# A change to a kernel

A Trainium2 kernel in Tile. Each change is traced through the code before it is run; then its result is given, and at the end why.

## The inputs

From the reference program:

~~~python
D_MODEL = 1024
BATCH = 1
SEQ = 512
DEPTH = 2
RW_HEADS = 8
RW_HEAD_DIM = 64
RW_WIDTH = RW_HEADS * RW_HEAD_DIM
RW_DECAY_RANK = 64
RW_ICLR_RANK = 64
RW_GATE_RANK = 128
RW_COLS = 3 * RW_WIDTH + RW_DECAY_RANK + RW_ICLR_RANK + RW_GATE_RANK
RW_GN_EPS = 64e-5
RET_HEADS = 4
RET_QK_DIM = 64
RET_V_DIM = 128
RET_QK_WIDTH = RET_HEADS * RET_QK_DIM
RET_V_WIDTH = RET_HEADS * RET_V_DIM
RET_COLS = 2 * RET_QK_WIDTH + 2 * RET_V_WIDTH
RET_CHUNK = 128
ROPE_BASE = 10000.0
SG_GROUPS = 4
SG_CHUNK = 128
SG_WIDTH = 512
SG_GROUP_DIM = SG_WIDTH // SG_GROUPS
SG_COLS = 2 * SG_WIDTH
N_BRANCH = 3
BRANCH_WIDTH = 512
GATE_COLS = N_BRANCH * D_MODEL
IN_COLS = RW_COLS + RET_COLS + SG_COLS + GATE_COLS
D_FF = 2816
CONV_WIDTH = 3
EPS = 1e-6
kernel_name = "hybrid_rwkv7_retention_sgu_gated_merge"
~~~

The reference program's inputs, by name, type and shape:

~~~text
x: float32 [1, 512, 1024]
norm1_g: float32 [2, 1024]
w_in: float32 [2, 1024, 7424]
rw_mu: float32 [2, 1792]
rw_w0: float32 [2, 512]
rw_w_up: float32 [2, 64, 512]
rw_a0: float32 [2, 512]
rw_a_up: float32 [2, 64, 512]
rw_g_up: float32 [2, 128, 512]
rw_k_k: float32 [2, 512]
rw_k_a: float32 [2, 512]
rw_r_k: float32 [2, 8, 64]
rw_lnx_g: float32 [2, 8, 64]
rw_lnx_b: float32 [2, 8, 64]
sg_ln_g: float32 [2, 512]
sg_ln_b: float32 [2, 512]
sg_w_s: float32 [2, 4, 128, 128]
sg_b: float32 [2, 4, 128]
w_branch: float32 [2, 3, 512, 1024]
w_out: float32 [2, 1024, 1024]
norm2_g: float32 [2, 1024]
ffn_w_up: float32 [2, 1024, 5632]
ffn_conv_w: float32 [2, 3, 5632]
ffn_conv_b: float32 [2, 5632]
ffn_w_down: float32 [2, 2816, 1024]
final_g: float32 [1024]
~~~

## The kernel

This version passes the check below. Parts that the changes do not touch are left out, as marked.

~~~python
import math
from contextlib import ExitStack
import numpy as np
import concourse.bass as bass
from concourse import mybir
F32 = mybir.dt.float32
F32R = mybir.dt.float32r
AF = mybir.ActivationFunctionType
ALU = mybir.AluOpType
AX = mybir.AxisListType
ADD, SUB, MUL, POW, MAX = ALU.add, ALU.subtract, ALU.mult, ALU.pow, ALU.max
L = 2
D = 1024
S = 512
NC = 4
# ... lines 16 to 34 stand in the diff
class Emit:
    def __init__(self, ctx, tc, a):
# ... lines 37 to 50 stand in the diff
        self.cnt += 1
        return f"{s}_{self.cnt}"
    def u(self, shape=(128, 512), dt=F32, n="u"):
        return self.up.tile(list(shape), dt, name=self.nm(n), tag="u")
    def acc(self, shape=(128, 512)):
        return self.pa.tile(list(shape), F32, name=self.nm("acc"), tag="acc")
    def sm(self, shape=(128, 512)):
        return self.ps.tile(list(shape), F32, name=self.nm("sm"), tag="sm")
    def fs(self, shape=(128, 512)):
        return self.pf.tile(list(shape), F32, name=self.nm("fs"), tag="fs")
    def small(self, shape, n="s", bufs=None):
        kw = {} if bufs is None else {"bufs": bufs}
        return self.sp.tile(list(shape), F32, name=self.nm(n), tag=n, **kw)
    def rw(self, shape, n, bufs):
        return self.rwp.tile(list(shape), F32, name=self.nm(n), tag=n, bufs=bufs)
    def r(self, shape=(128, 512), dt=F32, n="r"):
        return self.rg.tile(list(shape), dt, name=self.nm(n), tag="r")
    def wunit(self, src, n=512):
        nc = self.nc
        raw = self.wp.tile([128, 512], F32, name=self.nm("wr"), tag="wr")
        hi = self.wp.tile([128, 512], F32R, name=self.nm("wh"), tag="wh")
        lo = self.wp.tile([128, 512], F32R, name=self.nm("wl"), tag="wl")
# ... lines 73 to 77 left out
    def split(self, src, al=None):
        al = al or self.u
        hi, lo = al(dt=F32R, n="hi"), al(dt=F32R, n="lo")
        self.nc.scalar.copy(hi, src)
        self.nc.vector.tensor_tensor(lo, src, hi, op=SUB)
        return hi, lo
    def mm3(self, ps, w, x, start, stop):
        (wh, wl), (xh, xl) = w, x
        mm = self.nc.tensor.matmul
        mm(ps, wh, xl, start=start, stop=False)
        mm(ps, wh, xh, start=False, stop=False)
        mm(ps, wl, xh, start=False, stop=stop)
# ... lines 90 to 98 left out
    def colF(self, l, idx):
        ps = self.acc()
        self.matF(ps, self.a["wall"][l, idx], self.h)
        return ps
    def blkT(self, l, idx):
        nc = self.nc
        pss = [self.acc((128, 2, 256)), self.acc((128, 2, 256))]
        for q in range(4):
            wh, wl = self.wunit(self.a["wall"][l, idx + q // 2][:, (q % 2) * 512:(q % 2) * 512 + 512])
            for j in range(2):
                k = 2 * q + j
                xh, xl = self.h[k]
                ws = slice(j * 256, j * 256 + 256)
# ... lines 112 to 119 left out
    def norm_add(self, st, xj, gname=None):
        nc, V = self.nc, self.nc.vector
        j = len(st["z"])
        if gname is not None:
            z = self.u(n="z")
            V.tensor_scalar(z, xj, self.p(gname, j), None, op0=MUL)
            st["z"].append(self.split(z))
        else:
            st["z"].append(None)
        sq = self.u(n="sq")
        nc.scalar.activation(sq, xj, AF.Square)
        if st["acc"] is not None:
            V.tensor_tensor(sq, st["acc"], sq, op=ADD)
        st["acc"] = sq
    def norm_new(self):
        return {"z": [], "acc": None}
    def norm_end(self, st):
        nc, V = self.nc, self.nc.vector
        pt = self.sm((128, 4))
        for c in range(NC):
            nc.tensor.matmul(pt[:, c:c + 1], st["acc"][:, c * 128:c * 128 + 128], self.c("ones")[:, 0:1], start=True, stop=True)
        ms = self.small((128, 4), "ms")
# ... lines 142 to 152 stand in the diff
        self.h = st["z"]
    def c(self, n):
        i = list(CC).index(n)
        end = list(CC.values())[i + 1] if i + 1 < len(CC) else NCC
        return self.con[:, CC[n]:end]
    def p(self, n, j):
        return self.pc[:, PC[n] + j:PC[n] + j + 1]
    def run(self):
        nc, tc, a, V = self.nc, self.tc, self.a, self.nc.vector
        self.con = self.cp.tile([128, NCC], F32, name="con")
        self.load_pc(0)
        st = self.norm_new()
        for j in range(8):
            t = self.u(n="x")
# ... lines 167 to 172 stand in the diff
            mg = self.mixer(l)
            st = self.norm_new()
            x = self.wout(l, mg, xd, st)
            self.norm_end(st)
            act = self.ffn_up(l)
            st = self.norm_new()
            x, xd = self.ffn_down(l, act, x, st)
            self.rp.__exit__(None, None, None)
        self.norm_end(st)
        for j in range(8):
            t = self.u(n="o")
            V.scalar_tensor_tensor(t, x[j], self.p("fg", j), self.rsF, op0=MUL, op1=MUL)
            nc.sync.dma_start(a["out"][:, j, :], t)
    def load_pc(self, l):
        self.pc = self.sp.tile([128, NPC], F32, name=self.nm("pc"), tag="pc")
        self.nc.scalar.dma_start(self.pc, self.a["pcols"][l])
# ... lines 189 to 219 stand in the diff
            V.tensor_tensor(p, ps, self.rsF, op=MUL)
            t = self.r(n="rwc")
            A.activation(t, p, AF.Identity, scale=omu[:, m:m + 1])
# ... lines 223 to 241 stand in the diff
            rc.append(col(m))
# ... lines 243 to 267 stand in the diff
                T.matmul(pn[:, c, :], kkn[:, c * 128:c * 128 + 128], self.c("bones2"), start=True, stop=True)
            nn = self.small((128, 4, 2), "nn")
# ... lines 270 to 304 stand in the diff
        cols3(2)
        prep(1)
        cols3(3)
        prep(2)
        gd = col(13)
# ... lines 310 to 372 stand in the diff
            V.tensor_tensor(h8(y), h8(y), s1.unsqueeze(2).to_broadcast([128, 8, 64]), op=SUB)
            sq = self.r(n="ysq")
            A.activation(sq, y, AF.Square)
            s2 = self.small((128, 8), "s2")
            V.tensor_reduce(s2, h8(sq), axis=AX.X, op=ADD)
            V.tensor_scalar(s2, s2, 1.0 / 64, 64e-5, op0=MUL, op1=ADD)
            rs = self.small((128, 8), "rs8")
# ... lines 380 to 452 stand in the diff
        qkF = []
        kd = []
        for blk in range(2):
            pss = self.blkT(l, 14 + 2 * blk)
            tabC, tabS = self.u((128, 4, 128)), self.u((128, 4, 128))
            nc.scalar.dma_start(tabC, a["rot"][:, 2 * blk])
            nc.scalar.dma_start(tabS, a["rot"][:, 2 * blk + 1])
            ro = []
            for hf in range(2):
                s = self.u((128, 2, 256), n="qs")
                for e in range(2):
                    A.activation(s[:, e, :], pss[hf][:, e, :], AF.Identity, scale=rsT[:, 2 * hf + e:2 * hf + e + 1])
                src = s.rearrange("p c (h e d) -> p (c h) e d", e=2, d=32)
# ... lines 466 to 470 left out
                V.tensor_tensor(ov, src, Cc.unsqueeze(2).to_broadcast([128, 8, 2, 32]), op=MUL)
                V.tensor_tensor(b[:, :, 0, :], src[:, :, 1, :], Ss, op=MUL)
                V.tensor_tensor(b[:, :, 1, :], src[:, :, 0, :], Ss, op=MUL)
                V.tensor_tensor(ov[:, :, 0, :], ov[:, :, 0, :], b[:, :, 0, :], op=SUB)
                V.tensor_tensor(ov[:, :, 1, :], ov[:, :, 1, :], b[:, :, 1, :], op=ADD)
                ro.append(o)
                if blk == 1:
                    kk = self.u((128, 2, 256), n="kd")
# ... lines 479 to 481 left out
            fs = []
            for j in range(2):
                pt = self.fs()
# ... lines 485 to 505 left out
        for b in range(2):
            pss = self.blkT(l, 22 + 2 * b)
            row = []
            for hf in range(2):
# ... lines 510 to 512 left out
                th = self.u((128, 2, 256), n="sth")
# ... lines 514 to 519 left out
        for c in range(NC):
            cs = slice(c * 128, c * 128 + 128)
            scs = []
            for e in range(2):
                pS = self.fs((128, 2, 128))
                ks = slice(64 * e, 64 * e + 64)
# ... lines 526 to 528 left out
                V.tensor_tensor(sc, pS, self.c("rmask")[:, 256 * e:256 * e + 256].rearrange("p (h i) -> p h i", i=128), op=MUL)
                scs.append(sc)
            for e in range(2):
                pO = self.fs((128, 2, 128))
                ks = slice(64 * e, 64 * e + 64)
# ... lines 534 to 545 left out
                nc.gpsimd.tensor_tensor(rr, ss, self.c("mhalf")[:, 0:2], op=POW)
# ... lines 547 to 559 left out
                        V.scalar_tensor_tensor(Rn[:, j, :], R[:, j, :], self.c("rdec")[:, j:j + 1], pk[:, j, :], op0=MUL, op1=ADD)
# ... lines 561 to 563 left out
        for h in range(4):
            pt = self.fs()
# ... lines 566 to 568 left out
        self.yret = out
    def sgu(self, l):
        nc, V, A, T, a = self.nc, self.nc.vector, self.nc.scalar, self.nc.tensor, self.a
        vg = [self.u(n="sgv") for _ in range(NC)]
        for b in range(2):
            pss = self.blkT(l, 30 + 2 * b)
            for c in range(NC):
                A.activation(vg[c][:, b * 256:b * 256 + 256], pss[c // 2][:, c % 2, :], AF.Gelu, scale=self.rsT[:, c:c + 1])
            yield
        lg, lb = self.u(), self.u()
        nc.scalar.dma_start(lg, a["sglg"][l:l + 1, :].to_broadcast([128, 512]))
        nc.scalar.dma_start(lb, a["sglb"][l:l + 1, :].to_broadcast([128, 512]))
        for c in range(NC):
            st = self.small((128, 6), "bst")
            V.bn_stats(st, vg[c])
            mv = self.small((128, 2), "bmv")
            V.bn_aggr(mv, st)
            ve = self.small((128, 1), "bve")
            V.tensor_scalar(ve, mv[:, 1:2], 1e-6, None, op0=ADD)
            rs = self.small((128, 1), "brs")
            nc.gpsimd.tensor_tensor(rs, ve, self.c("mhalf")[:, 0:1], op=POW)
            V.tensor_scalar(vg[c], vg[c], mv[:, 0:1], rs[:, 0:1], op0=SUB, op1=MUL)
            V.tensor_tensor(vg[c], vg[c], lg, op=MUL)
            V.tensor_tensor(vg[c], vg[c], lb, op=ADD)
        bs = self.u((128, 4, 128))
# ... lines 594 to 600 stand in the diff
            ug = self.u(n="sgu")
            V.tensor_tensor(ug, pu, self.rsF, op=MUL)
            A.activation(ug, ug, AF.Gelu)
            pm = self.fs((128, 4, 128))
            for c in range(NC):
                T.matmul(pm[:, c, :], vg[c][:, g * 128:g * 128 + 128], ws[:, g, :], start=True, stop=True)
            t = self.u((128, 4, 128), n="sgm")
            V.tensor_tensor(t, pm, bs[:, g, :].unsqueeze(1).to_broadcast([128, 4, 128]), op=ADD)
            t2 = t.rearrange("p c i -> p (c i)")
            V.tensor_tensor(t2, t2, ug, op=MUL)
            out.append(self.split(t2, self.r))
            yield
        self.ysg = out
    def gate(self, l, br):
        out = []
        for m in range(8):
            pg = self.colF(l, 34 + br * 8 + m)
            t = self.u(n="gth")
            self.nc.vector.tensor_tensor(t, pg, self.rsF, op=MUL)
            self.nc.scalar.activation(t, t, AF.Tanh, scale=0.5)
            out.append(t)
        return out
    def merge(self, l, br, y, mg, th=None):
        nc, V = self.nc, self.nc.vector
        out = []
# ... lines 626 to 632 stand in the diff
                t = th[m]
            ps = self.acc()
            self.matF(ps, self.a["wall"][l, 58 + br * 4 + m // 2][:, (m % 2) * 512:(m % 2) * 512 + 512], y)
            V.scalar_tensor_tensor(t, t, 1.0, ps, op0=ADD, op1=MUL)
# ... lines 637 to 643 stand in the diff
        out = []
        for m in range(8):
            xi = self.u(n="xi")
            nc.sync.dma_start(xi, xd[m])
            ps = self.acc()
            self.matF(ps, self.a["wall"][l, 70 + m], mg)
            V.scalar_tensor_tensor(xi, ps, 0.5, xi, op0=MUL, op1=ADD)
            out.append(xi)
            self.norm_add(st, xi, "n2")
# ... lines 653 to 666 stand in the diff
            for j in (i, NFF + i):
                ps = self.acc()
                self.matF(ps, self.a["wall"][l, 78 + 2 * i + (j >= NFF)], self.h)
                u = self.u(n="fu")
                V.tensor_tensor(u, ps, self.rsF, op=MUL)
                t = self.u(n="cv")
                A.activation(t, u, AF.Identity, scale=self.p("cw2", j), bias=self.p("cb", j))
                V.scalar_tensor_tensor(t[:, 1:], u[:, :511], self.p("cw1", j), t[:, 1:], op0=MUL, op1=ADD)
                V.scalar_tensor_tensor(t[:, 2:], u[:, :510], self.p("cw0", j), t[:, 2:], op0=MUL, op1=ADD)
                cs.append(t)
            g, v = cs
            th = self.u(n="fth")
            A.activation(th, g, AF.Tanh, scale=0.5)
            V.scalar_tensor_tensor(th, th, 1.0, g, op0=ADD, op1=MUL)
            V.tensor_tensor(th, th, v, op=MUL)
            hi, lo = at(), at()
            A.copy(hi, th)
            V.tensor_tensor(lo, th, hi, op=SUB)
            act.append((hi, lo))
        return act
    def ffn_down(self, l, act, x, st):
        nc, V = self.nc, self.nc.vector
# ... lines 689 to 691 left out
        for m in range(8):
            ps = self.acc()
            self.matF(ps, self.a["wdn"][l, m], act)
            V.scalar_tensor_tensor(x[m], ps, 0.5, x[m], op0=MUL, op1=ADD)
            out.append(x[m])
            self.norm_add(st, x[m], "n1" if l < L - 1 else None)
            if l < L - 1:
                d = self.dp.tile([128, 512], F32, name=self.nm("xd"))
                nc.gpsimd.dma_start(d, x[m])
                xd.append(d)
        return out, xd
_INV_FREQ = [float.fromhex(s) for s in (
# ... lines 704 to 707 left out
    "0x1.1a71ec0000000p-7 0x1.a3b1680000000p-8 0x1.37d1120000000p-8 0x1.cf56460000000p-9 "
    "0x1.583e260000000p-9 0x1.ff85260000000p-10 0x1.7c0a780000000p-10 0x1.1a5b4a0000000p-10 "
    "0x1.a38fca0000000p-11 0x1.37b8240000000p-11 0x1.cf31380000000p-12 0x1.5822940000000p-12 "
    "0x1.ff5c2c0000000p-13 0x1.7bec160000000p-13 0x1.1a44b60000000p-13 0x1.a36e2e0000000p-14").split()]
def _constants():
    i = np.arange(128)
    con = {}
# ... lines 715 to 727 stand in the diff
    con["rmask"] = rm[:, [0, 2, 1, 3]].reshape(128, 512)
    con["kdec"] = np.exp((127.0 - i[:, None]) * lg[None]) * 0.125
    con["rdec"] = np.exp(128.0 * lg)[2 * np.arange(2)[None] + i[:, None] // 64]
    con["mhalf"] = np.full((128, 32), -0.5)
    c = np.concatenate([con[n] for n in CC], 1).astype(np.float32)
    ang = np.arange(S, dtype=np.float32)[:, None] * np.asarray(_INV_FREQ, np.float32)[None]
    cs = np.stack([np.cos(ang.astype(np.float64)), np.sin(ang.astype(np.float64))], 0)
    qd = np.exp((np.arange(S) % 128 + 1.0)[:, None] * lg[None])
    q = cs[:, :, None, :] * qd[None, :, :, None]
    k = np.repeat(cs[:, :, None, :], 4, 2)
    rot = np.concatenate([q, k], 0).reshape(4, 4, 128, 128).transpose(2, 0, 1, 3)
    return c, np.ascontiguousarray(rot).astype(np.float32)
def _chunks(w):
    K, N = w.shape
# ... lines 742 to 746 left out
def _layout(i):
    wall, wdn, pcols = [], [], []
    for l in range(L):
# ... lines 750 to 753 left out
        for j in range(2):
            parts.append(_tblock(w[:, RWC + 256 * j:RWC + 256 * j + 256]))
        for j in range(2):
            wv = w[:, RWC + 512 + 512 * j:RWC + 1024 + 512 * j].reshape(D, 4, 128)
            for e in range(2):
                parts.append(_tblock(wv[:, [e, e + 2]].reshape(D, 256)))
        parts.append(_chunks(w[:, b:b + 512]))
        for j in range(2):
            parts.append(_tblock(w[:, b + 512 + 256 * j:b + 768 + 256 * j]))
        parts.append(_chunks(w[:, gate0:]))
        for j in range(3):
            parts.append(_chunks(i["w_branch"][l, j]).reshape(4, 2, 128, 512).transpose(0, 2, 1, 3).reshape(4, 128, 1024))
        parts.append(_chunks(i["w_out"][l]))
# ... lines 767 to 773 stand in the diff
        pcols.append(np.concatenate([_cols(c[n]) for n in PC], 1))
    con, rot = _constants()
    return {
# ... lines 777 to 784 stand in the diff
    }
def kernel(**inputs):
    import concourse.bacc as _bacc
    import concourse.tile as _tile
    from concourse.bass_utils import run_bass_kernel_spmd as _run
    arrays = {n: np.ascontiguousarray(v) for n, v in _layout({n: np.asarray(v) for n, v in inputs.items()}).items()}
    nc = _bacc.Bacc("TRN2", target_bir_lowering=False, num_devices=1)
    args = {n: nc.dram_tensor(n, v.shape, F32, kind="ExternalInput").ap() for n, v in arrays.items()}
    args["out"] = nc.dram_tensor("out", (128, 8, S), F32, kind="ExternalOutput").ap()
# ... lines 794 to 797 left out
    return np.ascontiguousarray(y.transpose(1, 0, 2).reshape(D, S).T)[None]
~~~

## The check

Each version is built for the chip and then run in the instruction-level simulator with its race detector on. The run must end, and the outputs must be finite and agree with the reference within bounds. A version can fail by a data race, a semaphore race, a deadlock, NaN or inf, wrong values, a read of memory that it has not written, or a refusal by the build. The simulator fills memory that was never written with NaN and refuses most reads of bytes that still belong to an earlier tile. Tile gives a tile its slot at its first write; tiles of one tag take their slots in the order in which the code first writes them, while other ready work may be reordered; a deadlock over slots is found when the kernel is built.

## Change 1, to the kernel above

~~~diff
--- before.py
+++ after.py
@@ -16,19 +16,18 @@
 NFF = 22
 DFF = 2816
 RWC, RETC, SGC = 1792, 1536, 1024
-NU, NR, NFP = 36, 29, 18
+NU, NR, NFP = 33, 14, 39
 EXP_HALF = math.exp(-0.5)
 PC = {}
 _o = 0
-for _n, _w in (("n1", 8), ("mu", 14), ("kk", 4), ("ka", 4), ("a0", 4), ("rk", 4), ("lg", 4), ("lb", 4),
+for _n, _w in (("n1", 8), ("mu", 14), ("kk", 4), ("ka", 4), ("a0", 4), ("w0", 4), ("rk", 4), ("lg", 4), ("lb", 4),
                ("n2", 8), ("cw0", 44), ("cw1", 44), ("cw2", 44), ("cb", 44), ("fg", 8)):
     PC[_n] = _o
     _o += _w
 NPC = _o
 CC = {}
 _o = 0
-for _n, _w in (("ident", 128), ("mstr", 128), ("mmix", 384), ("tri", 128), ("trx", 128), ("bones", 128),
-               ("ones", 128), ("bones2", 2), ("rmask", 512), ("kdec", 4), ("rdec", 2), ("mhalf", 32)):
+for _n, _w in (("ident", 128), ("gmask", 128), ("le", 128), ("bones", 128), ("ones", 1), ("bones2", 2), ("rmask", 512), ("kdec", 4), ("rdec", 2), ("mhalf", 32)):
     CC[_n] = _o
     _o += _w
 NCC = _o
@@ -37,14 +36,13 @@
         self.tc, self.nc, self.a = tc, tc.nc, a
         tp = lambda n, b, **k: ctx.enter_context(tc.tile_pool(name=n, bufs=b, **k))
         self.cp = tp("cp", 1)
-        self.wp = tp("wp", 4)
+        self.wp = tp("wp", 3)
         self.up = tp("up", NU)
         self.rg = tp("rg", NR)
         self.sp = tp("sp", 2)
         self.pa = tp("pa", 3, space=bass.MemoryType.PSUM)
-        self.ps = tp("ps", 3, space=bass.MemoryType.PSUM)
+        self.ps = tp("ps", 4, space=bass.MemoryType.PSUM)
         self.pf = tp("pf", 1, space=bass.MemoryType.PSUM)
-        self.py = tp("py", 1, space=bass.MemoryType.PSUM)
         self.dp = tp("dp", 1, space=bass.MemoryType.DRAM)
         self.cnt = 0
     def nm(self, s):
@@ -142,11 +140,9 @@
         V.tensor_scalar(ms, pt, 1.0 / D, 1e-6, op0=MUL, op1=ADD)
         rs = self.small((128, 4), "rs")
         nc.gpsimd.tensor_tensor(rs, ms, self.c("mhalf")[:, 0:4], op=POW)
-        dg = self.u((128, 4, 128), n="dg")
+        pb = self.sm()
         for c in range(NC):
-            V.tensor_scalar(dg[:, c, :], self.c("ident"), rs[:, c:c + 1], None, op0=MUL)
-        pb = self.sm()
-        nc.tensor.matmul(pb, self.c("ones"), dg.rearrange("p c t -> p (c t)"), start=True, stop=True)
+            nc.tensor.transpose(pb[:, c * 128:c * 128 + 128], rs[:, c:c + 1].to_broadcast([128, 128]), self.c("ident"))
         rb = self.small((128, 512), "rsF", bufs=1)
         nc.scalar.copy(rb, pb)
         self.rsT, self.rsF = rs, rb
@@ -167,6 +163,11 @@
             nc.sync.dma_start(t, a["xT"][:, j, :])
             self.norm_add(st, t, "n1")
         nc.scalar.dma_start(self.con, a["con"])
+        self.rst = self.cp.tile([128, 512], F32, name="rst")
+        V.memset(self.rst, 1.0)
+        V.memset(self.rst[:, 0:512:64], 0.0)
+        self.bonesR = self.cp.tile([128, 128], F32R, name="bonesR")
+        nc.scalar.copy(self.bonesR, self.c("bones"))
         xd = [a["xT"][:, j, :] for j in range(8)]
         for l in range(L):
             self.norm_end(st)
@@ -189,31 +190,36 @@
     def mixer(self, l):
         with self.tc.tile_pool(name=f"rw{l}", bufs=1) as rp:
             self.rwp = rp
-            yrw = self.rwkv(l)
-            for _ in self.retention(l):
-                pass
-            for _ in self.sgu(l):
-                pass
-            mg = self.merge(l, 1, self.yret, None)
-            mg = self.merge(l, 2, self.ysg, mg)
-            th = self.gate(l, 0)
-            return self.merge(l, 0, yrw, mg, th)
+            st = self.rwkv(l)
+        self.rp = self.tc.tile_pool(name=f"ff{l}", bufs=NFP)
+        self.fp = self.rp.__enter__()
+        yrw = self.rwkv_out(l, *st)
+        for _ in self.retention(l):
+            pass
+        for _ in self.sgu(l):
+            pass
+        mg = self.merge(l, 1, self.yret, None)
+        mg = self.merge(l, 2, self.ysg, mg)
+        th = self.gate(l, 0)
+        return self.merge(l, 0, yrw, mg, th)
+    def f(self, shape=(128, 512), dt=F32, n="a"):
+        return self.fp.tile(list(shape), dt, name=self.nm(n), tag="a")
     def rwkv(self, l):
         nc, V, A, a = self.nc, self.nc.vector, self.nc.scalar, self.a
         T = nc.tensor
-        cols = {}
+        q8 = lambda t: t.rearrange("p (c t) -> p c t", t=64)
+        pcol = lambda n, w: self.pc[:, PC[n]:PC[n] + w]
         omu = self.small((128, 14), "omu")
-        V.tensor_scalar(omu, self.pc[:, PC["mu"]:PC["mu"] + 14], -1.0, 1.0, op0=MUL, op1=ADD)
-        ha0 = self.small((128, 4), "ha0")
-        V.tensor_scalar(ha0, self.pc[:, PC["a0"]:PC["a0"] + 4], 0.5, None, op0=MUL)
+        V.tensor_scalar(omu, pcol("mu", 14), -1.0, 1.0, op0=MUL, op1=ADD)
+        haw = self.small((128, 8), "haw")
+        V.tensor_scalar(haw, pcol("a0", 8), 0.5, None, op0=MUL)
         hka = self.small((128, 4), "hka")
-        V.tensor_scalar(hka, self.pc[:, PC["ka"]:PC["ka"] + 4], 0.5, None, op0=MUL)
+        V.tensor_scalar(hka, pcol("ka", 4), 0.5, None, op0=MUL)
         oka = self.small((128, 4), "oka")
-        V.tensor_scalar(oka, self.pc[:, PC["ka"]:PC["ka"] + 4], -0.5, 1.0, op0=MUL, op1=ADD)
-        wup = self.r((65, 512))
-        nc.scalar.dma_start(wup, a["wup1"][l])
-        aup = self.r()
-        nc.scalar.dma_start(aup[64:128, :], a["aup"][l])
+        V.tensor_scalar(oka, pcol("ka", 4), -0.5, 1.0, op0=MUL, op1=ADD)
+        wua = self.u(n="wua")
+        nc.scalar.dma_start(wua, a["wua"][l])
+        Wh, Wl = self.split(wua)
         def col(m):
             ps = self.colF(l, m)
             p = self.r(n="rwp")
@@ -223,19 +229,10 @@
             V.scalar_tensor_tensor(t[:, 1:], p[:, :511], self.p("mu", m), t[:, 1:], op0=MUL, op1=ADD)
             return t
         wa = col(12)
-        tw = self.r((65, 512), n="tw")
-        V.memset(tw[64:65, :], 1.0)
-        A.activation(tw[0:64, :], wa[0:64, :], AF.Tanh)
-        ldT = []
-        for c in range(NC):
-            ps = self.sm()
-            T.matmul(ps, tw[0:65, c * 128:c * 128 + 128], wup, start=True, stop=True)
-            t = self.r(n="ld")
-            A.activation(t, ps, AF.Tanh, scale=0.5)
-            V.tensor_scalar(t, t, -0.5 * EXP_HALF, -0.5 * EXP_HALF, op0=MUL, op1=ADD)
-            ldT.append(t)
-        MT = self.rwp.tile([128, 32, 128], F32, name=self.nm("MT"))
-        At, Rt, Bt, Kt, Vf, bv, fs = [], [], [], [], [], [], []
+        A.activation(wa[0:64, :], wa[0:64, :], AF.Tanh)
+        Xh, Xl = self.split(wa)
+        G = self.rwp.tile([128, 64, 128], F32, name=self.nm("G"))
+        AR, BK, Vf, bv, fs = [], [], [], [], []
         kc, rc = [], []
         def cols3(m):
             kc.append(col(4 + m))
@@ -243,25 +240,18 @@
             Vf.append(col(8 + m))
         def prep(m):
             k, r, v = kc[m], rc[m], Vf[m]
-            psi, psx = self.sm(), self.sm()
-            for c in range(NC):
-                cs = slice(c * 128, c * 128 + 128)
-                lw = ldT[c][:, m * 128:m * 128 + 128]
-                T.matmul(psi[:, cs], lw, self.c("tri"), start=True, stop=True)
-                T.matmul(psx[:, cs], lw, self.c("trx"), start=True, stop=True)
-            Ein, Eout, Eex = self.r(n="ei"), self.r(n="eo"), self.r(n="ee")
-            A.activation(Ein, psi, AF.Exp)
-            A.activation(Eout, psi, AF.Exp, scale=-1.0)
-            A.activation(Eex, psx, AF.Exp)
-            f = self.small((128, 4), "f", bufs=10)
-            V.reciprocal(f[:, 0:3], Eex[:, 128:512:128])
-            V.tensor_tensor(f[:, 0:3], f[:, 0:3], Ein[:, 127:511:128], op=MUL)
-            fs.append(f)
-            psa = self.sm()
-            T.matmul(psa, aup[64:128, m * 128:m * 128 + 128], wa[64:128, :], start=True, stop=True)
-            tha = self.r(n="tha")
-            A.activation(tha, psa, AF.Tanh, scale=0.5, bias=ha0[:, m:m + 1])
-            kkn = self.r(n="kkn")
+            ms = slice(m * 128, m * 128 + 128)
+            pL, pA = self.sm(), self.sm()
+            for i in range(3):
+                w, x = (Wh, Wh, Wl)[i], (Xl, Xh, Xh)[i]
+                for ks, o in ((slice(64, 128), pA), (slice(0, 64), pL)):
+                    T.matmul(o, w[ks, ms], x[ks, :], start=i == 0, stop=i == 2)
+            ar = self.rw((128, 8, 2, 64), "ar", 4)
+            bk = self.rw((128, 8, 2, 64), "bk", 4)
+            t1, t2, t3 = [self.rw((128, 2, 512), "cs", 3) for _ in range(3)]
+            ld, cm = t1[:, 0, :], t1[:, 1, :]
+            ci, tha = t2[:, 0, :], t2[:, 1, :]
+            kkn = t3[:, 0, :]
             A.activation(kkn, k, AF.Square, scale=self.p("kk", m))
             pn = self.sm((128, 4, 2))
             for c in range(NC):
@@ -270,35 +260,52 @@
             V.tensor_scalar(nn, pn, 1e-24, None, op0=MAX)
             rn = self.small((128, 4, 2), "rn")
             nc.gpsimd.tensor_tensor(rn, nn, self.c("mhalf")[:, 0:8].rearrange("p (a b) -> p a b", b=2), op=POW)
+            A.activation(ld, pL, AF.Tanh, scale=0.5, bias=haw[:, 4 + m:5 + m])
+            V.tensor_scalar(ld, ld, -0.5 * EXP_HALF, -0.5 * EXP_HALF, op0=MUL, op1=ADD)
+            V.tensor_tensor_scan(ci, self.rst, ld, 0.0, op0=MUL, op1=ADD)
+            V.tensor_tensor(q8(cm), q8(ci), q8(ci)[:, :, 31:32].to_broadcast([128, 8, 64]), op=SUB)
+            V.tensor_tensor(ld, cm, ld, op=SUB)
+            Eout, Ein, Eex = ci, cm, ld
+            A.activation(Eout, cm, AF.Exp, scale=-1.0)
+            A.activation(Eex, ld, AF.Exp)
+            A.activation(Ein, cm, AF.Exp)
+            f = self.small((128, 8), "f", bufs=10)
+            V.reciprocal(f[:, 0:7], Eex[:, 64:512:64])
+            V.tensor_tensor(f[:, 0:7], f[:, 0:7], Ein[:, 63:511:64], op=MUL)
+            fs.append(f)
+            A.activation(tha, pA, AF.Tanh, scale=0.5, bias=haw[:, m:m + 1])
             pr = self.sm()
-            rb = self.small((128, 4, 2, 64), "rb", bufs=1)
-            V.tensor_copy(rb, rn.unsqueeze(3).to_broadcast([128, 4, 2, 64]))
-            for c in range(NC):
-                T.matmul(pr[:, c * 128:c * 128 + 128], rb[:, c].rearrange("p a b -> p (a b)"), self.c("ident"), start=True, stop=True)
-            V.scalar_tensor_tensor(kkn, k, self.p("kk", m), pr, op0=MUL, op1=MUL)
-            at, bt, kt, rt = Eex, kkn, Eout, Ein
-            V.scalar_tensor_tensor(at, kkn, -1.0, Eex, op0=MUL, op1=MUL)
-            V.scalar_tensor_tensor(kkn, tha, 1.0, kkn, op0=ADD, op1=MUL)
-            V.scalar_tensor_tensor(bt, kkn, 0.5, Eout, op0=MUL, op1=MUL)
-            pms = [self.sm((128, 4, 128)) for _ in range(2)]
             for c in range(NC):
                 cs = slice(c * 128, c * 128 + 128)
-                for hh in range(2):
-                    ks = slice(64 * hh, 64 * hh + 64)
-                    T.matmul(pms[hh][:, c, :], bt[ks, cs], at[ks, cs], start=True, stop=True)
-            for hh in range(2):
-                u0 = 2 * m + hh
-                V.tensor_tensor(MT[:, u0:32:8, :], pms[hh], self.c("mstr").unsqueeze(1).to_broadcast([128, 4, 128]), op=MUL)
+                T.transpose(pr[:, cs], rn[:, c, 1:2].to_broadcast([128, 128]), self.c("ident"))
+                T.transpose(pr[0:64, cs], rn[:, c, 0:1].to_broadcast([128, 64]), self.c("ident"))
+            V.scalar_tensor_tensor(kkn, k, self.p("kk", m), pr, op0=MUL, op1=MUL)
+            V.scalar_tensor_tensor(ar[:, :, 0, :], q8(kkn), -1.0, q8(Eex), op0=MUL, op1=MUL)
+            V.scalar_tensor_tensor(kkn, tha, 1.0, kkn, op0=ADD, op1=MUL)
+            V.scalar_tensor_tensor(bk[:, :, 0, :], q8(kkn), 0.5, q8(Eout), op0=MUL, op1=MUL)
             V.tensor_scalar(tha, tha, hka[:, m:m + 1], oka[:, m:m + 1], op0=MUL, op1=ADD)
             kp = k
             V.tensor_tensor(kp, k, tha, op=MUL)
-            V.tensor_tensor(kt, kp, Eout, op=MUL)
-            V.tensor_tensor(rt, r, Ein, op=MUL)
+            V.tensor_tensor(bk[:, :, 1, :], q8(kp), q8(Eout), op=MUL)
+            V.tensor_tensor(ar[:, :, 1, :], q8(r), q8(Ein), op=MUL)
+            for g in range(2):
+                pgs = [self.sm((128, 4, 128)) for _ in range(2)]
+                for j in range(4):
+                    c = 4 * g + j
+                    for hh in range(2):
+                        ks = slice(64 * hh, 64 * hh + 64)
+                        T.matmul(pgs[hh][:, j, :], bk[ks, c, :, :].rearrange("p a t -> p (a t)"),
+                                 ar[ks, c, :, :].rearrange("p a t -> p (a t)"), start=True, stop=True)
+                for hh in range(2):
+                    u0 = (2 * m + hh) * 8 + 4 * g
+                    V.tensor_tensor(G[:, u0:u0 + 4, :], pgs[hh], self.c("gmask").unsqueeze(1).to_broadcast([128, 4, 128]), op=MUL)
             V.scalar_tensor_tensor(kp, r, self.p("rk", m), kp, op0=MUL, op1=MUL)
+            kh, kl = self.split(kp, self.r)
             pbn = self.sm()
-            T.matmul(pbn, self.c("bones"), kp, start=True, stop=True)
+            T.matmul(pbn, self.bonesR, kl, start=True, stop=False)
+            T.matmul(pbn, self.bonesR, kh, start=False, stop=True)
             V.tensor_tensor(kp, v, pbn, op=MUL)
-            At.append(at); Rt.append(rt); Bt.append(bt); Kt.append(kt); bv.append(kp)
+            AR.append(ar); BK.append(bk); bv.append(kp)
         cols3(0)
         cols3(1)
         prep(0)
@@ -310,63 +317,61 @@
         prep(3)
         A.activation(gd, gd, AF.Tanh, scale=0.5)
         V.tensor_scalar(gd, gd, 0.5, 0.5, op0=MUL, op1=ADD)
-        self.solve(MT)
+        self.solve(G)
         St = [None] * 4
         yT = []
-        for c in range(NC):
-            cs = slice(c * 128, c * 128 + 128)
-            py = self.py.tile([128, 512], F32, name=self.nm("py"), tag="py")
-            for m in range(4):
-                cst = self.rw((128, 9, 128), "cs", 3)
-                pt = self.sm((128, 3, 128))
-                for i, src in enumerate((Bt[m], Kt[m], Vf[m])):
-                    T.transpose(pt[:, i, :], src[:, cs], self.c("ident"))
-                tt = cst[:, 0:3, :]
-                A.copy(tt, pt)
-                mats = []
-                for hh in range(2):
-                    ks = slice(64 * hh, 64 * hh + 64)
-                    pm = self.sm((128, 3, 128))
-                    T.matmul(pm[:, 0, :], Kt[m][ks, cs], At[m][ks, cs], start=True, stop=True)
-                    T.matmul(pm[:, 1, :], Kt[m][ks, cs], Rt[m][ks, cs], start=True, stop=True)
-                    T.matmul(pm[:, 2, :], Bt[m][ks, cs], Rt[m][ks, cs], start=True, stop=True)
-                    mt = cst[:, 3 + 3 * hh:6 + 3 * hh, :]
-                    V.tensor_tensor(mt, pm, self.c("mmix").rearrange("p (a b) -> p a b", b=128), op=MUL)
-                    mats.append(mt)
-                pxs = self.sm((128, 3, 128))
-                px, pu, pS = pxs[:, 0, :], pxs[:, 1, :], pxs[:, 2, :]
-                if c > 0:
-                    T.matmul(px, At[m][:, cs], St[m], start=True, stop=False, skip_group_check=True)
-                for hh in range(2):
-                    vs = slice(64 * hh, 64 * hh + 64)
-                    T.matmul(px[:, vs], mats[hh][:, 0, :], tt[:, 2, vs], start=c == 0, stop=True, skip_group_check=True)
-                X = self.rw((128, 128), "X", 3)
-                A.copy(X, px)
-                for hh in range(2):
-                    vs = slice(64 * hh, 64 * hh + 64)
-                    T.matmul(pu[:, vs], MT[:, c * 8 + 2 * m + hh, :], X[:, vs], start=True, stop=True)
-                Uu = self.rw((128, 128), "U", 3)
-                A.copy(Uu, pu)
-                ms = slice(m * 128, m * 128 + 128)
-                if c > 0:
-                    T.matmul(py[:, ms], Rt[m][:, cs], St[m], start=True, stop=False, skip_group_check=True)
-                for hh in range(2):
-                    vs = slice(64 * hh, 64 * hh + 64)
-                    o = py[:, m * 128 + 64 * hh:m * 128 + 64 * hh + 64]
-                    T.matmul(o, mats[hh][:, 1, :], tt[:, 2, vs], start=c == 0, stop=False, skip_group_check=True)
-                    T.matmul(o, mats[hh][:, 2, :], Uu[:, vs], start=False, stop=True, skip_group_check=True)
-                if c < NC - 1:
-                    T.matmul(pS, tt[:, 0, :], Uu, start=True, stop=False)
-                    T.matmul(pS, tt[:, 1, :], tt[:, 2, :], start=False, stop=True)
-                    Sn = self.rw((128, 128), "S", 6)
-                    fcol = fs[m][:, c:c + 1]
-                    V.scalar_tensor_tensor(Sn, pS, fcol, self.c("bones"), op0=MUL, op1=MUL)
-                    if c > 0:
-                        V.scalar_tensor_tensor(Sn, St[m], fcol, Sn, op0=MUL, op1=ADD)
-                    St[m] = Sn
+        for c in range(8):
+            if c % 2 == 0:
+                y = self.r(n="y")
+            yr = slice(64 * (c % 2), 64 * (c % 2) + 64)
+            for mp in range(2):
+                pt = self.sm((128, 2, 2, 128))
+                w = self.rw((128, 3, 2, 128), "cs", 3)
+                BKT, VU, X = w[:, 0], w[:, 1], w[0:64, 2]
+                for i in range(2):
+                    m = 2 * mp + i
+                    if c == 0:
+                        T.matmul(pt[64:128, 1, i, :], Vf[m][:, 0:64], self.c("ident"), start=True, stop=True)
+                    else:
+                        T.transpose(pt[:, 1, i, :], Vf[m][:, c * 64 - 64:c * 64 + 64], self.c("ident"))
+                for i in range(2):
+                    m = 2 * mp + i
+                    T.transpose(pt[:, 0, i, :], BK[m][:, c, :, :].rearrange("p a t -> p (a t)"), self.c("ident"))
+                A.copy(VU[64:128], pt[64:128, 1])
+                A.copy(BKT, pt[:, 0])
+                for i in range(2):
+                    m = 2 * mp + i
+                    P = self.sm((128, 4, 128))
+                    hv = [slice(64 * hh, 64 * hh + 64) for hh in range(2)]
+                    gu = [(2 * m + hh) * 8 + c for hh in range(2)]
+                    z = c == 0
+                    if not z:
+                        T.matmul(P[:, 0, :], AR[m][:, c, :, :].rearrange("p a t -> p (a t)"), St[m], start=True, stop=False, skip_group_check=True)
+                    for hh in range(2):
+                        T.matmul(P[0:64, 0, hv[hh]], G[64:128, gu[hh], 0:64], VU[64:128, i, hv[hh]], start=z, stop=True, skip_group_check=True)
+                    A.copy(X[:, i, :], P[0:64, 0, :])
+                    for hh in range(2):
+                        T.matmul(P[0:64, 1, hv[hh]], G[0:64, gu[hh], 0:64], X[:, i, hv[hh]], start=z, stop=True, skip_group_check=True)
+                    A.copy(VU[0:64, i, :], P[0:64, 1, :])
+                    if c < 7:
+                        for hh in range(2):
+                            T.matmul(P[hv[hh], 2, 0:64], BKT[:, i, hv[hh]], VU[:, i, hv[hh]], start=z, stop=True, skip_group_check=True)
+                        Sn = self.rw((128, 128), "S", 5)
+                        fcol = fs[m][:, c:c + 1]
+                        if z:
+                            V.memset(Sn, 0.0)
+                        else:
+                            V.tensor_scalar(Sn, St[m], fcol, None, op0=MUL)
+                        for hh in range(2):
+                            d = Sn[hv[hh], hv[hh]]
+                            V.scalar_tensor_tensor(d, P[hv[hh], 2, 0:64], fcol[hv[hh]], d, op0=MUL, op1=ADD)
+                        St[m] = Sn
+                    for hh in range(2):
+                        T.matmul(P[64:128, 0, hv[hh]], G[:, gu[hh], 64:128], VU[:, i, hv[hh]], start=z, stop=True, skip_group_check=True)
+                    A.copy(y[yr, m * 128:m * 128 + 128], P[64:128, 0, :])
+            if c % 2 == 0:
+                continue
             h8 = lambda t: t.rearrange("p (h d) -> p h d", d=64)
-            y = self.r(n="y")
-            A.copy(y, py)
             s1 = self.small((128, 8), "s1")
             V.tensor_reduce(s1, h8(y), axis=AX.X, op=ADD)
             V.tensor_scalar(s1, s1, 1.0 / 64, None, op0=MUL)
@@ -380,73 +385,60 @@
             nc.gpsimd.tensor_tensor(rs, s2, self.c("mhalf")[:, 0:8], op=POW)
             V.tensor_tensor(h8(y), h8(y), rs.unsqueeze(2).to_broadcast([128, 8, 64]), op=MUL)
             yT.append(y)
-        gup = self.r()
+        return yT, bv, gd
+    def rwkv_out(self, l, yT, bv, gd):
+        nc, V, A, T, a = self.nc, self.nc.vector, self.nc.scalar, self.nc.tensor, self.a
+        gup = self.f()
         nc.scalar.dma_start(gup, a["gup"][l])
+        gw, gx = self.split(gup, self.f), self.split(gd, self.f)
         out = []
         for m in range(4):
+            ms = slice(m * 128, m * 128 + 128)
             pt = self.sm()
             for c in range(NC):
-                T.transpose(pt[:, c * 128:c * 128 + 128], yT[c][:, m * 128:m * 128 + 128], self.c("ident"))
-            t = self.r(n="yF")
+                T.transpose(pt[:, c * 128:c * 128 + 128], yT[c][:, ms], self.c("ident"))
+            t = self.f(n="yF")
             A.activation(t, pt, AF.Identity, scale=self.p("lg", m), bias=self.p("lb", m))
             V.tensor_tensor(t, t, bv[m], op=ADD)
             pg = self.sm()
-            T.matmul(pg, gup[:, m * 128:m * 128 + 128], gd, start=True, stop=True)
+            self.mm3(pg, (gw[0][:, ms], gw[1][:, ms]), gx, True, True)
             V.tensor_tensor(t, t, pg, op=MUL)
-            out.append(self.split(t, self.r))
+            out.append(self.split(t, self.f))
         return out
-    def solve(self, MT):
-        nc, V, A, T = self.nc, self.nc.vector, self.nc.scalar, self.nc.tensor
-        rp = self.rwp
+    def solve(self, G):
+        V, A, T = self.nc.vector, self.nc.scalar, self.nc.tensor
+        flat = lambda t: t.rearrange("p t s -> p (t s)")
         NS = self.rw((128, 32, 32), "cs", 3)
         TS = self.rw((128, 32, 32), "cs", 3)
-        TMP = rp.tile([128, 256], F32, name=self.nm("TMP"))
+        TMP = self.rwp.tile([128, 256], F32, name=self.nm("TMP"))
         V.memset(TS, 0.0)
-        V.memset(TS.rearrange("p t s -> p (t s)")[:, 0:1024:33], 1.0)
-        for b in range(4):
-            P = slice(32 * b, 32 * b + 32)
-            V.transpose(NS[P, :, :], MT[P, :, 32 * b:32 * b + 32].rearrange("p u t -> p t u"))
+        V.memset(flat(TS)[:, 0:1024:33], 1.0)
+        grp = [(b, h, slice(64 * b + 32 * h, 64 * b + 32 * h + 32)) for b in range(2) for h in range(2)]
+        blk = lambda b, h: G[32 * b:32 * b + 32, 32 * h:32 * h + 32, 32 * b:32 * b + 32].rearrange("p u t -> p t u")
+        for b, h, P in grp:
+            V.transpose(NS[P, :, :], blk(b, h))
         for k in range(31):
             r, c = 31 - k, k + 1
             tmp = TMP[:, :r * c].rearrange("p (r c) -> p r c", c=c)
             V.tensor_tensor(tmp, NS[:, k + 1:, k:k + 1].to_broadcast([128, r, c]),
                             TS[:, k:k + 1, :c].to_broadcast([128, r, c]), op=MUL)
             V.tensor_tensor(TS[:, k + 1:, :c], TS[:, k + 1:, :c], tmp, op=ADD)
-        for b in range(4):
-            P = slice(32 * b, 32 * b + 32)
-            V.transpose(MT[P, :, 32 * b:32 * b + 32].rearrange("p u t -> p t u"), TS[P, :, :])
-        TD = self.rw((128, 32, 32), "cs", 3)
-        V.transpose(TD.rearrange("p u s -> p s u"), TS.rearrange("p t s -> p s t"))
+        TD = [NS[0:32], self.rw((128, 32, 32), "cs", 3)[0:32]]
+        for h in range(2):
+            V.transpose(TD[h].rearrange("p u s -> p s u"), TS[32 * h:32 * h + 32].rearrange("p t s -> p s t"))
+        for b, h, P in grp:
+            V.transpose(blk(b, h), TS[P, :, :])
         for g in range(4):
-            us = range(8 * g, 8 * g + 8)
-            gs = slice(8 * g, 8 * g + 8)
-            z = self.sm((128, 8, 32))
+            us = range(16 * g, 16 * g + 16)
+            z = self.sm((128, 16, 32))
             for i, u in enumerate(us):
-                for q in (0, 64):
-                    T.matmul(z[q + 32:q + 64, i, :], MT[q:q + 32, u, q + 32:q + 64], TD[q:q + 32, u, :], start=True, stop=True)
-            zs = self.r((128, 8, 32), n="zs")
-            for q in (0, 64):
-                A.copy(zs[q + 32:q + 64], z[q + 32:q + 64])
-            pt = self.sm((128, 8, 32))
+                T.matmul(z[32:64, i, :], G[0:32, u, 32:64], TD[u // 32][:, u % 32, :], start=True, stop=True)
+            zs = self.r((128, 16, 32), n="zs")
+            A.copy(zs[32:64], z[32:64])
+            pt = self.sm((128, 16, 32))
             for i, u in enumerate(us):
-                for q in (0, 64):
-                    T.matmul(pt[q:q + 32, i, :], zs[q + 32:q + 64, i, :], MT[q + 32:q + 64, u, q + 32:q + 64], start=True, stop=True)
-            for q in (0, 64):
-                A.copy(MT[q:q + 32, gs, q + 32:q + 64], pt[q:q + 32])
-            pa = self.sm((64, 8, 64))
-            for i, u in enumerate(us):
-                T.transpose(pa[:, i, :], MT[0:64, u, 0:64], self.c("ident")[0:64, 0:64])
-            Aa = self.r((64, 8, 64), n="Aa")
-            A.copy(Aa, pa)
-            z = self.sm((128, 8, 64))
-            for i, u in enumerate(us):
-                T.matmul(z[64:128, i, :], MT[0:64, u, 64:128], Aa[:, i, :], start=True, stop=True)
-            Z = self.r((128, 8, 64), n="Z")
-            A.copy(Z[64:128], z[64:128])
-            pt = self.sm((64, 8, 64))
-            for i, u in enumerate(us):
-                T.matmul(pt[:, i, :], Z[64:128, i, :], MT[64:128, u, 64:128], start=True, stop=True)
-            A.copy(MT[0:64, gs, 64:128], pt)
+                T.matmul(pt[0:32, i, :], zs[32:64, i, :], G[32:64, u, 32:64], start=True, stop=True)
+            A.copy(G[0:32, 16 * g:16 * g + 16, 32:64], pt[0:32])
     def retention(self, l):
         nc, V, A, T, a = self.nc, self.nc.vector, self.nc.scalar, self.nc.tensor, self.a
         ident, rsT = self.c("ident"), self.rsT
@@ -594,7 +586,7 @@
         nc.scalar.dma_start(bs.rearrange("p g i -> p (g i)"), a["sgb"][l:l + 1, :].to_broadcast([128, 512]))
         ws = self.u((128, 4, 128))
         nc.scalar.dma_start(ws, a["sgw"][l])
-        V.tensor_tensor(ws, ws, self.c("mmix")[:, 128:256].unsqueeze(1).to_broadcast([128, 4, 128]), op=MUL)
+        V.tensor_tensor(ws, ws, self.c("le").unsqueeze(1).to_broadcast([128, 4, 128]), op=MUL)
         out = []
         for g in range(4):
             pu = self.colF(l, 26 + g)
@@ -626,7 +618,7 @@
         for m in range(8):
             if th is None:
                 pg = self.colF(l, 34 + br * 8 + m)
-                t = self.r(n="gth")
+                t = self.f(n="gth")
                 V.tensor_tensor(t, pg, self.rsF, op=MUL)
                 nc.scalar.activation(t, t, AF.Tanh, scale=0.5)
             else:
@@ -637,7 +629,7 @@
             if mg is not None:
                 V.tensor_tensor(mg[m], mg[m], t, op=ADD)
                 t = mg[m]
-            out.append(t if th is None else self.split(t, self.r))
+            out.append(t if th is None else self.split(t, self.f))
         return out
     def wout(self, l, mg, xd, st):
         nc, V = self.nc, self.nc.vector
@@ -653,14 +645,10 @@
         return out
     def ffn_up(self, l):
         nc, V, A = self.nc, self.nc.vector, self.nc.scalar
-        self.rp = self.tc.tile_pool(name=f"ff{l}", bufs=NFP)
-        fp = self.rp.__enter__()
         nt = [0]
         def at():
             nt[0] += 1
-            if nt[0] <= NFP:
-                return fp.tile([128, 512], F32R, name=self.nm("ah"), tag="a")
-            return self.r(dt=F32R, n="ah")
+            return (self.f if nt[0] <= NFP else self.r)(dt=F32R, n="ah")
         act = []
         for i in range(NFF):
             cs = []
@@ -715,13 +703,10 @@
     con["ident"] = np.eye(128)
     lt = (i[:, None] < i[None, :]).astype(np.float64)
     le = (i[:, None] <= i[None, :]).astype(np.float64)
-    con["mstr"] = lt
-    con["mmix"] = np.concatenate([lt, le, le], 1)
-    mid = (i[:, None] <= 63) * np.ones((128, 128))
-    con["tri"] = le - mid
-    con["trx"] = lt - mid
+    con["le"] = le
+    con["gmask"] = np.tile(np.concatenate([lt[:64, :64], le[:64, :64]], 1), (2, 1))
     con["bones"] = ((i[:, None] // 64) == (i[None, :] // 64)).astype(np.float64)
-    con["ones"] = np.ones((128, 128))
+    con["ones"] = np.ones((128, 1))
     con["bones2"] = ((i[:, None] // 64) == np.arange(2)[None]).astype(np.float64)
     lg = np.log(1.0 - 2.0 ** (-5.0 - np.arange(4))).astype(np.float32).astype(np.float64)
     rm = le[:, None, :] * np.exp(-(i[:, None, None] + 1.0) * lg[None, :, None]) * 0.125
@@ -767,7 +752,7 @@
         parts.append(_chunks(i["ffn_w_up"][l]).reshape(2, NFF, 128, 1024).transpose(1, 0, 2, 3).reshape(2 * NFF, 128, 1024))
         wall.append(np.concatenate(parts, 0))
         wdn.append(_chunks(i["ffn_w_down"][l]))
-        c = {"n1": i["norm1_g"][l], "mu": i["rw_mu"][l], "kk": i["rw_k_k"][l], "ka": i["rw_k_a"][l], "a0": i["rw_a0"][l],
+        c = {"n1": i["norm1_g"][l], "mu": i["rw_mu"][l], "kk": i["rw_k_k"][l], "ka": i["rw_k_a"][l], "a0": i["rw_a0"][l], "w0": i["rw_w0"][l],
              "rk": i["rw_r_k"][l], "lg": i["rw_lnx_g"][l], "lb": i["rw_lnx_b"][l], "n2": i["norm2_g"][l],
              "cw0": i["ffn_conv_w"][l, 0], "cw1": i["ffn_conv_w"][l, 1], "cw2": i["ffn_conv_w"][l, 2],
              "cb": i["ffn_conv_b"][l], "fg": i["final_g"]}
@@ -777,8 +762,7 @@
         "xT": i["x"][0].T.reshape(8, 128, S).transpose(1, 0, 2),
         "con": con, "rot": rot,
         "wall": np.stack(wall), "wdn": np.stack(wdn), "pcols": np.stack(pcols),
-        "wup1": np.concatenate([i["rw_w_up"], i["rw_w0"][:, None, :]], 1),
-        "aup": i["rw_a_up"], "gup": i["rw_g_up"],
+        "wua": np.concatenate([i["rw_w_up"], i["rw_a_up"]], 1), "gup": i["rw_g_up"],
         "sglg": i["sg_ln_g"], "sglb": i["sg_ln_b"],
         "sgb": i["sg_b"].reshape(L, 512),
         "sgw": i["sg_w_s"].transpose(0, 3, 1, 2),
~~~

### Trace

1. Hunks in order.
 - Constants: NU 36→33, NR 29→14, NFP 18→39; `w0` joins PC; CC loses mstr, mmix, tri and trx, gains gmask and le, and `ones` shrinks to one column.
 - Pools: wp 4→3, ps 3→4, py gone.
 - `norm_end`: the broadcast goes through a transpose.
 - `run`: adds `rst` and `bonesR`.
 - `mixer`: the rw pool closes after `rwkv`, then the ff pool opens.
 - `rwkv`: chunks of 64; decay by scan; G of 64 units; tags ar, bk, cs, S.
 - `rwkv_out`, `solve`, `merge`, `ffn_up`: move to tag "a", and `solve` inverts 64-blocks.
 - Layout: gains `wua`, drops `wup1` and `aup`.

2. PSUM banks: pa 3 + ps 4 + pf 1 = 8, exactly the banks the Trainium skill gives. `self.py` has no printed user left.

3. SBUF, as a difference from the passing version.
 - rw pool now: G 32768, ar 16384, bk 16384, cs 3×4096 = 12288, S 5×512 = 2560, TMP 1024; sum 81408.
 - rw pool before: MT 16384, cs 3×4608 = 13824, X 1536, U 1536, S 3072, TMP 1024; sum 37376. Growth is 44032.
 - Savings: up 3×2048 = 6144, rg 15×2048 = 30720, wp one slot of three tags = 6144, rb 2048; sum 45056.
 - cp: 1065 columns = 4260, plus 2048 and 512, makes 6820 against 1704×4 = 6816. The small growths of f, haw and pc come to at most a few hundred bytes.
 - ff is 39×2048 = 79872, below rw, and is not open at the same time. The total therefore falls by several hundred bytes from one that fitted.

4. Do 14 "r" slots suffice in `rwkv`? After `cols3(3)` before `prep(2)`: bv and Vf of m=0,1 are 4, and three tiles each for m=2,3 are 6; 10. `kh, kl` make 12. At `prep(3)`: 3+3 for m=0..2, less one since `kp = k` reuses kc, gives 6, plus 3 for m=3, plus gd, plus 2: 12. In the chunk loop: bv 4, Vf 4, gd 1, y up to 4, ysq 1: 14, exactly full. `ysq` frees before the next y needs a slot, since 13 remain only at the end.

5. Tag "a": yrw is 8; mg 8; the final split 16; sum 32, below 39, plus a transient gth. `ffn_up` takes 39 and then 5 from r. Earlier tiles free after `wout`. Some "u" users in `retention` are left out. `sgu` shows h 16, vg 4, bs and ws 2, ug and t 2 to 3, so 33 leaves about 8 for what retention holds.

6. Tag "cs" in `prep`: first writes are t3 (Square), t1 (ld), t2 (scan): three slots. `solve` uses NS, TS and one TD, with `NS[0:32]` reused after the last NS read: three. The chunk loop uses one `w` per mp.

7. Tag "S": four live, plus one Sn. The old St's readers are the P matmul and `tensor_scalar(Sn, St[m], ...)`, both issued before the next Sn, so five close it.

8. Decay. `rst` is 0 at columns 0,64,…,448, so the scan restarts per chunk. `cm` subtracts index 31; `ld` becomes the exclusive sum. Eout overwrites ci only after cm has read it. `f[:, 0:7]`: Eex at 64..448 (7 values), Ein at 63..447 (7). Since f = Ein(end)/Eex(next start), the state moves from one midpoint to the next; only c<7 reads fcol.

9. pL and pA: `w[ks, ms]`, `x[ks, :]` share partitions 0:64 or 64:128, with separate banks for the two row tiles. `wua` stacks w_up then a_up; haw columns 4..7 are w0, following a0 in PC and in `pcols`. The tanh touches only rows 0:64. That matches the old bias row.

10. The broadcast transposes: output row i, column j is rn[j, c, 1]; then rows 0:64 are overwritten with head 0. In order on one engine and one bank, so the values are right. A stationary operand with step 0 is the newest form here; the Trainium skill does not say it is forbidden, and its column-step range for fast loads contains 0.

11. G: rows 0:64 are b, 64:128 are k; columns 0:64 are a (strict mask), 64:128 are r (inclusive). `u0` covers 8·(2m+hh)+4g..+3, all 64 units. pgs has one bank per row half.

12. `solve`: `blk(b, h)` is G[s, u, t] of diagonal block b; NS[u, t, s] fills partitions 64b+32h, all four quadrants. Recurrence and back-transpose agree. TD[h] = T11[t, u, s], from partitions 32h with b=0. z = N21·T11, then pt[s, t] = T21[t, s], stored at G[0:32, u, 32:64]. Could G[32:64, u, 0:32] pollute U? The strict mask made it zero. Input and output quadrants differ on these single-input transposes; the Vector hang rule concerns two SBUF inputs, so it does not apply.

13. Chunk c=0: every P matmul has start=True and none accumulates on another; clearing bits leaves data. `pt[0:64, 1]` is unwritten but only rows 64:128 are copied. VU[0:64] is filled from P[:,1] before BKT·VU reads it. Sn is memset.

14. Chunk c=3: the AR matmul with start=True spans 128 partitions, so it clears the whole bank in four quadrants. The Trainium skill's zero region says exactly this. P[0:64, 0] then adds; P[0:64, 1] and P[hv, 2] meet clear bits and overwrite; P[64:128, 0] adds the r part onto its state term. Columns are disjoint: 0:128, 128:256, 256:320.

15. Could PE writes of differing row tiles meet in P? The 64-row writes to P[:,0] and P[:,1] are separated by `A.copy(X...)`; the others use K=128, apart from the G[64:128] add that directly follows AR. The skill's collision measurement concerns row tiles of one tiling mode, and a full-height tile is not such a pair. Chunk 7 skips the state and writes y rows 64:128.

16. Of the earlier tiles, `rwkv_out` reads only yT, bv, gd (rg), pc and con, none of them in the closed rw pool. `le` replaces the old mmix middle part, which was le. `ones` is read only at column 0 in the printed lines.

17. No fault was found. The riskiest access is the start=False write to `P[hv[hh], 2, 0:64]`, closed by the start=True AR matmul over the bank (start=z at c=0). Remaining doubt lies in builder rules for broadcast transposes and in slot pressure from unprinted retention lines. The forecast is a pass.

Verdict before the run: it passes the check (chance of passing: 77 in 100).

### Result

The version passed the check.

## Why change 1 passed

A near version deadlocked:

~~~text
DeadlockException: Deadlock detected!
Tile hi_706_3734 (needed by I-3736, InstTensorCopy from kernel.py::79) is waiting for a slot of tag 'r' of pool 'rg' (bufs=14); all of that tag's slots are held by hi_395_2091, hi_400_2108, hi_405_2125, hi_410_2142, hi_670_3578, hi_682_3630, hi_694_3682, lo_396_2092, lo_401_2109, lo_406_2126, lo_411_2143, lo_671_3579, lo_683_3631, lo_695_3683.
Tile wh_842_4403 (needed by I-4406, InstTensorCopy from kernel.py::73) is waiting for a slot of tag 'wh' of pool 'wp' (bufs=3); all of that tag's slots are held by wh_814_4260, wh_826_4321, wh_838_4382.
[cut]
~~~

From that version to this one (the hunks that bear on the fault; 2 others are left out):

~~~diff
--- before.py
+++ after.py
@@ -191,7 +191,8 @@
         with self.tc.tile_pool(name=f"rw{l}", bufs=1) as rp:
             self.rwp = rp
-            yrw = self.rwkv(l)
+            st = self.rwkv(l)
         self.rp = self.tc.tile_pool(name=f"ff{l}", bufs=NFP)
         self.fp = self.rp.__enter__()
+        yrw = self.rwkv_out(l, *st)
         for _ in self.retention(l):
             pass
@@ -381,7 +386,10 @@
             V.tensor_tensor(h8(y), h8(y), rs.unsqueeze(2).to_broadcast([128, 8, 64]), op=MUL)
             yT.append(y)
-        gup = self.r()
+        return yT, bv, gd
+    def rwkv_out(self, l, yT, bv, gd):
+        nc, V, A, T, a = self.nc, self.nc.vector, self.nc.scalar, self.nc.tensor, self.a
+        gup = self.f()
         nc.scalar.dma_start(gup, a["gup"][l])
-        gw, gx = self.split(gup, self.r), self.split(gd, self.r)
+        gw, gx = self.split(gup, self.f), self.split(gd, self.f)
         out = []
         for m in range(4):
@@ -390,5 +398,5 @@
             for c in range(NC):
                 T.transpose(pt[:, c * 128:c * 128 + 128], yT[c][:, ms], self.c("ident"))
-            t = self.r(n="yF")
+            t = self.f(n="yF")
             A.activation(t, pt, AF.Identity, scale=self.p("lg", m), bias=self.p("lb", m))
             V.tensor_tensor(t, t, bv[m], op=ADD)
@@ -396,5 +404,5 @@
             self.mm3(pg, (gw[0][:, ms], gw[1][:, ms]), gx, True, True)
             V.tensor_tensor(t, t, pg, op=MUL)
-            out.append(self.split(t, self.r))
+            out.append(self.split(t, self.f))
         return out
     def solve(self, G):
~~~

It holds because `yrw` no longer shares tag "r" with the splits of `sgu`. Both live long: `yrw` is read last, by `self.merge(l, 0, yrw, mg, th)`, and `self.ysg` only by the merge before it. Each is four hi/lo pairs, 8 tiles.

In the near version `out.append(self.split(t, self.r))` put `yrw` in "r" (14 slots). The holders show it. The pairs from `hi_395`, `hi_400`, `hi_405` and `hi_410` step by 5 names, as the `rwkv_out` loop body does (pt, yF, pg, hi, lo). `hi_670`, `hi_682` and `hi_694` step by 12, which likely makes them the splits of `sgu`, `out.append(self.split(t2, self.r))`. The fourth, `hi_706`, finds 8 + 6 = 14 slots held. Nothing frees them, since `self.merge(l, 2, self.ysg, mg)` needs all four pairs of `self.ysg`, and the merge that reads `yrw` waits behind it for weight slots. The `wh_842` wait is likely a consequence.

Now `self.split(t, self.f)` sends `yrw` to tag "a" with 39 slots, and `mixer` opens that pool before `rwkv_out`. During `sgu`, "r" then needs 8 for `ysg`. The older kernel had `NR` 29, which held 16. The rule, slots held until the last reader, comes from the code and the message. Two hunks between the versions are not printed; the printed part of the message names only slots of the tags "r" and "wh".

The trace in hindsight. The forecast was right. Step 5 decided it by placing `yrw` in tag "a" (32 of 39), but no step counted the 8 "r" tiles of `sgu` beside it; step 4 counts "r" inside `rwkv` only.

Step 1 is false in listing `solve` among those that "move to tag "a"": its tiles keep tag "cs" and `self.r`, as in `zs = self.r((128, 16, 32), n="zs")`.

Step 4: "3+3 for m=0..2, less one" "gives 6" is false: bv 3 plus Vf 3 is 6 with nothing taken off; its total of 12 stands.

Step 12: "Input and output quadrants differ" is false for b=0, h=0, where both are partitions 0:32.

Step 5 rested on left-out retention lines. The pass settles those slots, and that the builder accepts the broadcast transposes of step 10; a run on the chip is not run.

To carry over. When a pool tag is cut (here "r" from 29 to 14), add up at each later stage every tile of that tag still waiting for its last reader, including results kept for a merge that comes after other producers.
